# A change to a kernel

A Trainium2 kernel in raw Bass. Each change is traced through the code before it is run; then its result is given, and at the end why.

## The inputs

From the reference program:

~~~python
D_MODEL = 1024
BATCH = 1
SEQ = 256
DEPTH = 1
DEC_BATCH = 8
DEC_SEQ = 8
PAST_LEN = 2048
PAGE_SIZE = 128
N_MEM = 256
D_A = D_MODEL // 2
CONV_A = 3
D_B = D_MODEL // 2
CONV_B = 31
N_XHEADS = 4
XHEAD_DIM = D_MODEL // 8
D_X = N_XHEADS * XHEAD_DIM
N_BRANCH = 3
D_IN = 3 * D_A + 2 * D_B + D_X + N_BRANCH * D_MODEL
N_EXPERTS = 32
TOP_K = 4
D_FF = D_MODEL
SWIGLU_LIMIT = 7.0
SWIGLU_ALPHA = 1.702
MOE_BLOCK = 128
EPS = 1e-5
kernel_name = 'hybrid_gatedconv_conformer_memxattn_moe_step'
_drawn_inputs = setup_inputs
def setup_inputs(seed: int = 0) -> dict:
    key = jax.random.key(seed)
    ks = jax.random.split(key, 40)
    D = D_MODEL
    L = DEPTH
    def nrm(k, shape, scale):
        return scale * jax.random.normal(k, shape, jnp.float32)
    return {
        'x_prompt': nrm(ks[0], (BATCH, SEQ, D), 1.0),
        'x_sample': nrm(ks[1], (DEC_BATCH, DEC_SEQ, D), 1.0),
        'mem_prompt': nrm(ks[2], (BATCH, N_MEM, D), 1.0),
        'state_conv_a': nrm(ks[3], (L, DEC_BATCH, CONV_A - 1, D_A), 1.0),
        'state_conv_b': nrm(ks[4], (L, DEC_BATCH, CONV_B - 1, D_B), 0.5),
        'cache_mem_k': nrm(ks[5], (L, DEC_BATCH, N_MEM, N_XHEADS, XHEAD_DIM), 1.0),
        'cache_mem_v': nrm(ks[6], (L, DEC_BATCH, N_MEM, N_XHEADS, XHEAD_DIM), 1.0),
        'norm_mix': 1.0 + nrm(ks[7], (L, D), 0.02),
        'w_in': nrm(ks[8], (L, D, D_IN), D ** -0.5),
        'w_conv_a': nrm(ks[9], (L, CONV_A, D_A), CONV_A ** -0.5),
        'w_out_a': nrm(ks[10], (L, D_A, D), D_A ** -0.5),
        'w_conv_b': nrm(ks[11], (L, CONV_B, D_B), CONV_B ** -0.5),
        'b_conv_b': nrm(ks[12], (L, D_B), 0.02),
        'ln_conv_b_g': 1.0 + nrm(ks[13], (L, D_B), 0.02),
        'ln_conv_b_b': nrm(ks[14], (L, D_B), 0.02),
        'w_out_b': nrm(ks[15], (L, D_B, D), D_B ** -0.5),
        'norm_mem': 1.0 + nrm(ks[16], (L, D), 0.02),
        'w_mem_kv': nrm(ks[17], (L, D, 2 * D_X), D ** -0.5),
        'w_out_x': nrm(ks[18], (L, D_X, D), D_X ** -0.5),
        'w_o': nrm(ks[19], (L, D, D), D ** -0.5),
        'norm_ffn': 1.0 + nrm(ks[20], (L, D), 0.02),
        'w_router': nrm(ks[21], (L, D, N_EXPERTS), D ** -0.5),
        'b_router': nrm(ks[22], (L, N_EXPERTS), 0.01),
        'w_gu': nrm(ks[23], (L, N_EXPERTS, D, 2 * D_FF), D ** -0.5),
        'b_gu': nrm(ks[24], (L, N_EXPERTS, 2 * D_FF), 0.01),
        'w_dn': nrm(ks[25], (L, N_EXPERTS, D_FF, D), D_FF ** -0.5),
        'b_dn': nrm(ks[26], (L, N_EXPERTS, D), 0.01),
        'norm_final': 1.0 + nrm(ks[27], (D,), 0.02),
    }
def setup_inputs(seed=0):
    import zlib
    import numpy as np
    out = dict(_drawn_inputs(seed))
    spreads = {}
    factors = {'ln_conv_b_b': 2.735,
     'norm_mem': 2.854,
     'b_router': 3.011,
     'b_gu': 8.0,
     'b_dn': 8.0,
     'norm_final': 9.64,
     'ln_conv_b_g': 2.717}
    for name, (base, spread) in spreads.items():
        noise = np.random.default_rng([zlib.crc32(name.encode()), seed]).standard_normal(out[name].shape)
        drawn = base * np.exp(spread * noise) if base else spread * noise
        out[name] = __import__('jax').numpy.asarray(drawn.astype(out[name].dtype))
    for name, factor in factors.items():
        out[name] = (out[name] * factor).astype(out[name].dtype)
    return out
~~~

## The kernel

This version passes the check below. Parts that the changes do not touch are left out, as marked.

~~~python
import concourse.bass as bass
from concourse import mybir
from contextlib import ExitStack
F32 = mybir.dt.float32
I32 = mybir.dt.int32
U32 = mybir.dt.uint32
ALU = mybir.AluOpType
ACT = mybir.ActivationFunctionType
AX = mybir.AxisListType
P = 128
D = 1024
KT = D // P
SEQ = 256
NS, LS = 8, 8
T = SEQ + NS * LS
TT = 3
ROWS = [P, P, T - 2 * P]
# ... lines 18 to 22 left out
NE, TOPK = 32, 4
# ... lines 24 to 26 left out
WIN, BLK = 128, 64
WINDOWS = -(-T // WIN)
RING = 8
SKIP = 1 << 22
# ... lines 31 to 41 left out
STREAM = [(0, c) for c in range(4)]
# ... lines 43 to 45 left out
AT = {ec: m for m, ec in enumerate(STREAM)}
# ... lines 47 to 72 left out
def program(nc, a, o, ctx):
    def sb(name, shape, dt=F32):
        return ctx.enter_context(nc.sbuf_tensor(name, shape, dt))
    def sem(name):
        return ctx.enter_context(nc.semaphore(name))
    ring = sb("ring", [P, SLOTS, 4096])
    X = sb("X", [P, TT, D])
    XN = sb("XN", [P, TT, D])
    arena = sb("arena", [P, 19872])
    PS = ctx.enter_context(nc.psum_tensor("PS", [P, 8, 512], F32))
    def view(at, *dims):
        n = 1
        for d in dims:
            n *= d
        v = arena[:, at:at + n]
        names = "abcdef"[:len(dims)]
        if len(dims) > 1:
            v = v.rearrange(f"p ({' '.join(names)}) -> p {' '.join(names)}",
                            **{names[i]: dims[i] for i in range(1, len(dims))})
        return v
# ... lines 93 to 102 left out
    memx = view(10208, 2, D)
# ... lines 104 to 106 left out
    nmixB = view(12768, D)
# ... lines 108 to 110 left out
    junk = view(16864, D)
# ... lines 112 to 117 left out
    xnf = XN[:, :, :].rearrange("p a b -> p (a b)")
    oT = xnf[:, 0:HEADS * T].rearrange("p (h t) -> p h t", h=HEADS)
    kTs = xnf[:, HEADS * T:HEADS * T + D].rearrange("p (h m) -> p h m", h=HEADS)
    oRows = xnf[:, HEADS * T + D:HEADS * T + D + HD]
    xf = X[:, :, :].rearrange("p a b -> p (a b)")
# ... lines 123 to 138 left out
    cntf = view(9792, NE)
    cnti = view(9824, NE).bitcast(I32)
    maxf = view(9856, 2)
# ... lines 142 to 151 stand in the diff
    ZI = [view(12320 + 2 * NE * i, 2, NE).bitcast(I32) for i in range(2)]
    h2T = view(12768, 2, KT, P)
    slots = view(14816, TT, TOPK, P)
    hot = view(17120, 2, P)
    spare = [view(10208, 2 * D), view(12768, 2 * D)]
# ... lines 157 to 163 stand in the diff
    XG = [view(15328, D), view(18400, D)]
    Zs = view(16352, 2, 512)
    bias = view(17376, 2, 512)
    spread = XN[:, 2, :].rearrange("p (g n) -> p g n", g=2)
    nffnB = view(18400, D)
    final = XN
    ident = sb("ident", [P, P])
    ones = sb("ones", [P, P])
    onesC = sb("onesC", [P, P])
    before = sb("before", [P, P])
# ... lines 174 to 176 left out
    worth = sb("worth", [P, TT, TOPK, 2])
    skip = sb("skip", [P, 1])
    CW = sb("CW", [P, CT, CA + CB + 3])
# ... lines 180 to 187 left out
    WB, WA, BB, LG, LB = 0, CB, CB + CA, CB + CA + 1, CB + CA + 2
# ... lines 189 to 194 left out
    loaded = [sem(f"loaded{i}") for i in range(SLOTS)]
    x_rows = [sem(f"x_rows{tt}") for tt in range(TT)]
    nmix_in, mem_in, small_in, state_in, x_again = (
        sem(s) for s in ("nmix_in", "mem_in", "small_in", "state_in", "x_again"))
    low_in = [sem(f"low_in{i}") for i in range(RING - SLOTS)]
    keys_in = [sem(f"keys_in{i}") for i in range(4)]
    outs, consts = sem("outs"), sem("consts")
    x_normed, mem_normed = sem("x_normed"), sem("mem_normed")
    xt_done, xt_read, mt_done, mt_read = sem("xt_done"), sem("xt_read"), sem("mt_done"), sem("mt_read")
    st_in_done, st_in_read = sem("st_in_done"), sem("st_in_read")
    z_done, z_read, pool_mul = sem("z_done"), sem("z_read"), sem("pool_mul")
    kv_done, kv_read, kt_done, kt_read = sem("kv_done"), sem("kv_read"), sem("kt_done"), sem("kt_read")
    so_packed, so_done, so_read = sem("so_packed"), sem("so_done"), sem("so_read")
    dve_chain, act_chain = sem("dve_chain"), sem("act_chain")
    convb_done, conva_done = sem("convb_done"), sem("conva_done")
    mean_done, centred, squared, var_done, ln_std, ln_scaled, branchB = (
        sem(s) for s in ("mean_done", "centred", "squared", "var_done", "ln_std", "ln_scaled", "branchB"))
    sc_done, mx_ready, exp_done, p_ready = sem("sc_done"), sem("mx_ready"), sem("exp_done"), sem("p_ready")
    pt_done, pt_read, o_done, o_read = sem("pt_done"), sem("pt_read"), sem("o_done"), sem("o_read")
    o_rows_read, o_turned = sem("o_rows_read"), sem("o_turned")
    kts_done, kts_read = sem("kts_done"), sem("kts_read")
    y_done, gated, merged_ready, wo_done, x2_ready = (
        sem(s) for s in ("y_done", "gated", "merged_ready", "wo_done", "x2_ready"))
    ffn_sq, ffn_normed, ht_done, ht_read, logits_done = (
        sem(s) for s in ("ffn_sq", "ffn_normed", "ht_done", "ht_read", "logits_done"))
    top_ready, exp4, masks_ready, pos_done, cnt_done, cnt_ready, hot_ready = (
# ... lines 221 to 238 stand in the diff
    w_kv = a["w_mem_kv"][0].rearrange("(p k) n -> p k n", p=P)
    w_o = a["w_o"][0].rearrange("(t p) n -> p t n", p=P)
    wgu = a["w_gu"][0].rearrange("e (p k) n -> e p k n", p=P)
# ... lines 242 to 248 left out
    def moe_ring(m, k):
        s = moe_slot(m)
        v = ring[:, s, :] if s < SLOTS else ring_low[:, s - SLOTS, :]
        return v.rearrange("p (k n) -> p k n", k=k)
# ... lines 253 to 256 left out
        if tt < 2:
            return PS[:, 6 + half, :].rearrange("p (k t) -> p k t", k=4)
        return PS[:, 2 + half, 0:256].rearrange("p (k t) -> p k t", k=4)
# ... lines 260 to 268 stand in the diff
    @block.sync
    def _(sp):
        for tt in range(2):
            sp.dma_start(X[:, tt, :], x_p[:, tt, :]).then_inc(x_rows[tt], 16)
        sp.dma_start(X[0:ROWS[2], 2, :], x_s).then_inc(x_rows[2], 16)
# ... lines 274 to 299 left out
        for n in range(NMIX):
# ... lines 301 to 303 left out
            if CHUNKS[n] == "gA0":
# ... lines 305 to 317 left out
                sp.dma_start(X[:, 0:2, :], x_p).then_inc(x_again, 16)
                sp.dma_start(X[0:ROWS[2], 2, :], x_s).then_inc(x_again, 16)
        def expert_chunk(m):
            e, c = STREAM[m]
            if c < 4:
                return sp.dma_start(moe_ring(m, 2), wgu[e, :, 2 * c:2 * c + 2, :])
            return sp.dma_start(moe_ring(m, 4), wdn[e, c - 4])
# ... lines 325 to 344 left out
        sp.wait_ge(cnt_ready, 1)
        most = sp.value_load(maxi[0:1, 0:1], min_val=0, max_val=T)
        def over_stream(w):
            sp.wait_ge(main["actT_ready"], NE * w)
# ... lines 349 to 355 left out
            sp.wait_ge(main["scattered"], 32 * NE * (w + 1))
        with sp.If(most > WIN):
            over_stream(1)
            with sp.If(most > 2 * WIN):
                over_stream(2)
                sp.nop()
# ... lines 362 to 372 stand in the diff
            sp.dma_start(y_p[:, tt, :], final[:, tt, :]).then_inc(outs, 16)
        sp.wait_ge(fin_out, 3)
        sp.dma_start(o["y_sample"].rearrange("s l d -> (s l) d"), final[0:ROWS[2], 2, :]).then_inc(outs, 16)
        sp.wait_ge(outs, 16 * 10)
    @block.gpsimd
    def _(pool):
        nc.gpsimd.memset(ident[:], 0.0)
# ... lines 380 to 382 left out
        nc.gpsimd.memset(ones[:], 1.0).then_inc(consts, 1)
        pool.wait_ge(consts, 1)
        nc.gpsimd.affine_select(out=ident[:], in_=ident[:], compare_op=ALU.not_equal, fill=1.0, base=0,
                                pattern=[[-1, P]], channel_multiplier=1).then_inc(consts, 1)
        nc.gpsimd.affine_select(out=before[:], in_=before[:], compare_op=ALU.is_gt, fill=0.0, base=0,
                                pattern=[[1, P]], channel_multiplier=-1)
        nc.gpsimd.iota(iota_e[:], [[1, NE]], base=0, channel_multiplier=0, allow_small_or_imprecise_dtypes=True)
        nc.gpsimd.iota(iota_r[:], [[512, NE]], base=512, channel_multiplier=0, allow_small_or_imprecise_dtypes=True)
# ... lines 391 to 398 stand in the diff
            pool.wait_ge(z_read, j + 1)
            t = tmp[:, j % 2, :]
            nc.gpsimd.tensor_tensor(dst_p, dst_p, t[:, 0:SEQ], ALU.mult)
            nc.gpsimd.tensor_tensor(dst_s, dst_s, t[:, SEQ:T].rearrange("p (s l) -> p s l", s=NS), ALU.mult) \
# ... lines 403 to 414 left out
        def gather(v, e):
            if NE * v + e > 1:
                pool.wait_ge(main["xt_turned"], NE * v + e - 1)
            nc.gpsimd.indirect_dma_start(
                out=XG[e % 2][:], out_offset=None, in_=h_rows,
# ... lines 420 to 437 stand in the diff
                    scatter(v, e - 3)
            for e in range(NE - 3, NE):
                scatter(v, e)
        pool.wait_ge(h_out, 48)
        window(0)
        pool.wait_ge(cnt_ready, 1)
        most = pool.value_load(maxi[0:1, 0:1], min_val=0, max_val=T)
        with pool.If(most > WIN):
            window(1)
            with pool.If(most > 2 * WIN):
                window(2)
# ... lines 449 to 452 left out
    def _(act):
# ... lines 454 to 464 left out
        act.wait_ge(consts, 1)
        for tt in range(TT):
            r = ROWS[tt]
            act.wait_ge(x_rows[tt], 16)
            link(nc.scalar.activation(junk[0:r, :], X[0:r, tt, :], ACT.Square, accum_out=ss[0:r, tt:tt + 1]))
            nc.scalar.activation(ss[0:r, tt:tt + 1], ss[0:r, tt:tt + 1], ACT.Sqrt, bias=eps[0:r, :],
                                 scale=1.0 / D).then_inc(ffn_sq, 1)
        for tt in range(TT):
            r = ROWS[tt]
            act.wait_ge(xt_done, 2 * tt + 2)
            nc.scalar.activation(hT[:, 4:8, tt * P:tt * P + r],
                                 PS[:, 2 * tt + 1, 0:4 * r].rearrange("p (k t) -> p k t", k=4), ACT.Copy) \
# ... lines 477 to 483 left out
        def mem_norm():
# ... lines 485 to 487 left out
            nc.scalar.activation(ss[:, 3:5], ss[:, 3:5], ACT.Sqrt, bias=eps[:], scale=1.0 / D).then_inc(ffn_sq, 1)
        def mem_turned():
            act.wait_ge(small_in, 16 * 8)
            for k in range(KT):
                act.wait_ge(mt_done, k + 1)
                nc.scalar.activation(memT[:, k, :], PS[:, 4 + k % 4, 0:MEM], ACT.Copy, scale=nmem[:, k:k + 1]) \
# ... lines 494 to 500 left out
        def split(dst_p, dst_s, z):
            nc.scalar.activation(dst_p, z[:, 0:SEQ], ACT.Copy)
# ... lines 503 to 521 left out
        for i in range(4):
            act.wait_ge(kv_done, i + 1)
            nc.scalar.activation(kvn[:, i % 2, i // 2, :], PS[:, 4 + i, :], ACT.Copy).then_inc(kv_read, 1)
# ... lines 525 to 528 left out
        for i, (dst, n) in enumerate(((outB[:, 0], 4 * PADB), (outB[:, 1], 4 * PADB), (outBp, PADB),
                                      (outA, NS * PADA), (outAp, PADA))):
            act.wait_ge(so_done, i + 1)
            nc.scalar.activation(dst[0:n, :], PS[0:n, 6 + i % 2, :], ACT.Copy).then_inc(so_read, 1)
        for h in range(HEADS):
            j, z = z_tile()
            nc.scalar.activation(qT[:, h, 0:T], z, ACT.Copy).then_inc(z_read, 1)
        for ct in range(CT):
            to_tmp(ACT.Copy, (pool_mul, 8 + max(ct - 1, 0)))
# ... lines 538 to 540 left out
        def exps(i, units, psum, dst):
            for u in range(units):
                last = nc.scalar.activation(dst[:, u, :], psum[:, u * MEM:(u + 1) * MEM], ACT.Exp,
                                            bias=mx[:, i, u:u + 1], scale=SC, accum_out=sm[:, i, u:u + 1])
# ... lines 545 to 550 left out
        for h in range(HEADS):
# ... lines 552 to 554 left out
            nc.scalar.activation(pT[:, h % 2].rearrange("p m t -> p (m t)"), PS[:, 4 + h, :], ACT.Copy) \
                .then_inc(pt_read, 1)
        act.wait_ge(ln_scaled, 1)
        for ct in range(CT):
            nc.scalar.activation(convB[:, ct, :], convB[:, ct, :], ACT.Silu, bias=CW[:, ct, LB:LB + 1],
                                 scale=CW[:, ct, LG:LG + 1]).then_inc(branchB, 1)
# ... lines 561 to 564 left out
        def keys_t(s):
            act.wait_ge(kts_done, s + 1)
            act.wait_ge(sc_done, HEADS + s)
            nc.scalar.activation(kTs[:].rearrange("p h m -> p (h m)"), PS[:, 4:6, :].rearrange("p a b -> p (a b)"),
                                 ACT.Copy).then_inc(kts_read, 1)
# ... lines 570 to 574 left out
        def sample_pt(s):
# ... lines 576 to 578 left out
            nc.scalar.activation(pT[:, s % 2].rearrange("p m t -> p (m t)")[:, 0:MEM], PS[:, 7, 0:MEM], ACT.Copy) \
# ... lines 580 to 595 left out
        act.dma_start(nffnB[:], a["norm_ffn"].partition_broadcast(P)).then_inc(nffn_in, 16)
        for q in range(4):
            act.dma_start(bias[32 * q:32 * q + 32], b_gu[:, :, q // 2, :]).then_inc(bias_in, 16)
# ... lines 599 to 604 stand in the diff
            link(nc.scalar.activation(junk2[0:r, :], X[0:r, tt, :], ACT.Square, accum_out=ss[0:r, tt:tt + 1]))
            nc.scalar.activation(ss[0:r, tt:tt + 1], ss[0:r, tt:tt + 1], ACT.Sqrt, bias=eps[0:r, :],
                                 scale=1.0 / D).then_inc(ffn_sq, 1)
        def turned(tt):
            r = ROWS[tt]
            for half in range(2) if tt == 2 else (1,):
                act.wait_ge(ht_done, 2 * tt + half + 1)
                nc.scalar.activation(h2T[:, tt % 2, 4 * half:4 * half + 4, 0:r], turn_half(tt, half), ACT.Copy) \
# ... lines 613 to 625 left out
        def move_tokens(v, e):
            act.wait_ge(main["xt_turned"], NE * v + e + 1)
            nc.scalar.activation(xT[:].rearrange("p k t -> p (k t)"), PS[:, 6:8, :].rearrange("p a b -> p (a b)"),
                                 ACT.Copy).then_inc(main["xT_ready"], 1)
        def move_out(v, e):
# ... lines 631 to 637 stand in the diff
            for e in range(NE):
                act.wait_ge(main["g_ready"], NE * v + e + 1)
                nc.scalar.activation(sbuf[:], gbuf[:], ACT.Sigmoid, scale=ALPHA).then_inc(main["sig_done"], 1)
                if e + 1 < NE:
                    move_tokens(v, e + 1)
                elif v == 0:
                    act.wait_ge(gt_done, 1)
                    nc.scalar.activation(GT[0:NE, :], PS[0:NE, 7, 0:T], ACT.Copy).then_inc(gt_ready, 1)
                if e >= 1:
                    move_out(v, e - 1)
                act.wait_ge(main["ta_done"], NE * v + e + 1)
                nc.scalar.activation(actT[:].rearrange("p b j t -> p b (j t)"), PS[:, 6:8, :], ACT.Copy) \
                    .then_inc(main["actT_ready"], 1)
            move_out(v, NE - 1)
        act.wait_ge(first_done, 1)
        nc.scalar.activation(xT[:].rearrange("p k t -> p (k t)"), PS[:, 0:2, :].rearrange("p a b -> p (a b)"), ACT.Copy) \
            .then_inc(first_copied, 1)
        for tt in range(TT):
            r = ROWS[tt]
            act.wait_ge(top_ready, tt + 1)
            nc.scalar.activation(EX[0:r, tt, :], L[0:r, tt, :], ACT.Exp, bias=ss[0:r, 4 + tt:5 + tt]).then_inc(exp4, 1)
# ... lines 659 to 667 stand in the diff
            act.wait_ge(main["gathered1"], 16 * (NE // 2) * (w + 1))
            act.wait_ge(main["scattered"], 32 * NE * (w + 1))
        with act.If(most > WIN):
            over_window(1)
            with act.If(most > 2 * WIN):
                over_window(2)
                act.nop()
            act.nop()
        act.nop()
# ... lines 677 to 683 stand in the diff
                                 scale=1.0 / D).then_inc(ffn_sq, 1)
    @block.vector
    def _(dve):
# ... lines 687 to 693 left out
        link(nc.vector.memset(skip[0:64, :], float(SKIP)))
        link(nc.vector.memset(skip[64:128, :], float(SKIP + 1)))
        dve.wait_ge(nmix_in, 16)
        def norm_x(tt):
            r = ROWS[tt]
            dve.wait_ge(ffn_sq, tt + 1)
            link(nc.vector.reciprocal(rstd[0:r, tt:tt + 1], ss[0:r, tt:tt + 1]))
            nc.vector.scalar_tensor_tensor(XN[0:r, tt, :], X[0:r, tt, :], rstd[0:r, tt:tt + 1], nmixB[0:r, :],
                                           ALU.mult, ALU.mult).then_inc(x_normed, 1)
        def x_turned(tt):
            r = ROWS[tt]
# ... lines 705 to 715 left out
        for mt in range(2):
            nc.vector.tensor_scalar(memx[:, mt, :], memx[:, mt, :], rstd[:, 3 + mt:4 + mt], None, ALU.mult) \
# ... lines 718 to 731 left out
        dve.wait_ge(consts, 3)
        dve.wait_ge(st_in_read, 4)
        def conv(width, ext, zs, out, w0, pad, ct, bias_col, done):
            prev = None
            out_s = out[:, ct, SEQ:T].rearrange("p (s l) -> p s l", s=NS)
            for t in range(width):
                wt = CW[:, ct, w0 + t:w0 + t + 1]
                for dst, src in ((out[:, ct, 0:SEQ], ext[:, ct, t:t + SEQ]), (out_s, zs[:, :, t:t + LS])):
                    if t >= 1:
                        dve.wait_ge(dve_chain, chain[0] - 1)
                    if t == 0:
                        if bias_col is None:
                            ins = nc.vector.tensor_scalar(dst, src, wt, None, ALU.mult)
                        else:
                            ins = nc.vector.tensor_scalar(dst, src, wt, bias_col, ALU.mult, ALU.add)
# ... lines 747 to 762 left out
        def maxima(i, units, psum):
            dve.wait_ge(sc_done, i + 1)
            link(nc.vector.tensor_reduce(mx[:, i, 0:units], psum, AX.X, ALU.max))
            nc.vector.tensor_scalar(mx[:, i, 0:units], mx[:, i, 0:units], -SC, None, ALU.mult).then_inc(mx_ready, 1)
# ... lines 767 to 785 left out
        def gate_tile(g):
# ... lines 787 to 792 left out
            else:
                if g > 8:
                    dve.wait_ge(merged_ready, g - 8)
                nc.vector.tensor_tensor(tmp2[:], PS[:, 2 + g % 2, 0:T], tmp[:, g % 2, :], ALU.mult).then_inc(gated, 1)
                dve.wait_ge(gated, g + 1)
                nc.vector.tensor_tensor(merged[:, m, :], merged[:, m, :], tmp2[:], ALU.add).then_inc(merged_ready, 1)
# ... lines 799 to 824 left out
        def add_x(tt):
            r = ROWS[tt]
            dve.wait_ge(wo_done, tt + 1)
            if tt < 2:
                x = X[:, tt, :].rearrange("p (a b) -> p a b", a=2)
                nc.vector.tensor_tensor(x, PS[:, 2 * tt:2 * tt + 2, :], x, ALU.add).then_inc(x2_ready, 1)
# ... lines 831 to 835 left out
        def norm(tt):
# ... lines 837 to 840 left out
            for i in range(parts):
                k0, k1 = i * KT // parts, (i + 1) * KT // parts
                nc.vector.scalar_tensor_tensor(
# ... lines 844 to 846 left out
                    ALU.mult, ALU.mult).then_inc(ffn_normed, 1)
# ... lines 848 to 851 left out
        def choose(tt):
# ... lines 853 to 858 left out
            link(nc.vector.tensor_tensor(hits[0:r], iota_e[0:r, None, :].to_broadcast([r, TOPK, NE]),
                                         idxf[0:r, tt, 0:TOPK, None].to_broadcast([r, TOPK, NE]), ALU.is_equal))
            link(nc.vector.tensor_reduce(M[0:r, tt, :], hits[0:r].rearrange("p j e -> p e j"), AX.X, ALU.add))
            dve.sem_inc(masks_ready, 1)
            nc.vector.tensor_scalar(ss[0:r, 4 + tt:5 + tt], top[0:r, tt, 0:1], -1.0, None, ALU.mult) \
                .then_inc(top_ready, 1)
        def list_slots(tt, where):
            r = ROWS[tt]
            nc.vector.tensor_tensor(entries[0:r, tt], picks[0:r, tt, :, None, :].to_broadcast([r, TOPK, 2, NE]),
                                    worth[0:r, tt, :, :, None].to_broadcast([r, TOPK, 2, NE]), ALU.mult)
            nc.vector.tensor_tensor(slots[0:r, tt], iota_s[0:r, None, :].to_broadcast([r, TOPK, WIN]),
                                    where[0:r, tt, 0:TOPK, None].to_broadcast([r, TOPK, WIN]), ALU.is_equal) \
                .then_inc(main["listed"], 1)
        def counts():
# ... lines 873 to 875 left out
            link(nc.vector.tensor_reduce(maxf[:, 0:1], cntf[:], AX.X, ALU.max))
            nc.vector.tensor_copy(maxi[:, 0:1], maxf[:, 0:1]).then_inc(cnt_ready, 1)
        def order(tt):
            r = ROWS[tt]
            dve.wait_ge(pos_done, tt + 1)
            bank, col = (6, tt * NE) if tt < 2 else (4, 0)
            link(nc.vector.tensor_tensor(R[0:r, tt, :], PS[0:r, bank, col:col + NE], M[0:r, tt, :], ALU.mult))
            nc.vector.tensor_scalar(hot[0:r, tt % 2, :], iota_s[0:r, :], 512.0, R[0:r, tt, 0:1], ALU.add, ALU.is_equal) \
# ... lines 884 to 888 left out
            nc.vector.tensor_tensor(picks[0:r, tt], R[0:r, tt, None, :].to_broadcast([r, TOPK, NE]),
                                    R8[0:r, tt, 0:TOPK, None].to_broadcast([r, TOPK, NE]), ALU.is_equal)
# ... lines 891 to 893 left out
        def fetch_list(v):
            dve.wait_ge(main["table_done"], v + 1)
            nc.vector.tensor_scalar(TG[min(v, 1)], PS[:, 7, 0:NE], float(SKIP), None, ALU.add) \
                .then_inc(main["tg_ready"], 1)
            nc.vector.tensor_copy(rowdest, PS[:, 7, NE:2 * NE]).then_inc(main["dest_ready"], 1)
        def row_list(v):
            dve.wait_ge(main["moved"], v + 1)
            nc.vector.tensor_scalar(ZI[min(v, 1)], PS[:, 5, 128:128 + 2 * NE].rearrange("p (b e) -> p b e", b=2),
                                    skip[:, 0:1], None, ALU.add).then_inc(main["zi_ready"], 1)
# ... lines 903 to 917 left out
        dve.wait_ge(main["xt_turned"], 1)
        dve.wait_ge(first_copied, 1)
        first = xT[:].rearrange("p k t -> p (k t)")
# ... lines 921 to 926 stand in the diff
            link(nc.vector.tensor_tensor(gpick[0:r, tt], picks[0:r, tt],
                                         EX[0:r, tt, None, :].to_broadcast([r, TOPK, NE]), ALU.mult))
# ... lines 929 to 938 stand in the diff
                nc.vector.stream_shuffle(spread, bias[:], mask=[e] * 32).then_inc(main["spread_ready"], 1)
                dve.wait_ge(main["spread_ready"], n)
                dve.wait_ge(main["gu_done"], n)
                if n == 1:
                    row_list(0)
                g_bias, u_bias = (spread[:, i:i + 1, :].to_broadcast([P, 2, 512]) for i in range(2))
                nc.vector.tensor_tensor(gbuf[:], PS[:, 0:2, :], g_bias, ALU.add).then_inc(main["g_added"], 1)
                nc.vector.tensor_tensor(ubuf[:], PS[:, 2:4, :], u_bias, ALU.add).then_inc(main["gu_read"], 1)
                dve.wait_ge(main["g_added"], n)
                nc.vector.tensor_scalar(gbuf[:], gbuf[:], LIMIT, None, ALU.min).then_inc(main["g_ready"], 1)
                dve.wait_ge(main["gu_read"], n)
                nc.vector.tensor_scalar(ubuf[:], ubuf[:], LIMIT, -LIMIT, ALU.min, ALU.max) \
                    .then_inc(main["u_clipped"], 1)
                dve.wait_ge(main["g_ready"], n)
                dve.wait_ge(main["u_clipped"], n)
                nc.vector.scalar_tensor_tensor(ubuf[:], ubuf[:], 1.0, gbuf[:], ALU.add, ALU.mult) \
                    .then_inc(main["prod"], 1)
                dve.wait_ge(main["prod"], n)
                dve.wait_ge(main["sig_done"], n)
# ... lines 958 to 965 stand in the diff
            dve.wait_ge(bd_done, tt + 1)
            for h in range(2):
# ... lines 968 to 979 stand in the diff
            dve.wait_ge(main["shifted"], w)
            for tt in range(TT):
# ... lines 982 to 987 stand in the diff
            with dve.If(most > 2 * WIN):
                over_window(2)
# ... lines 990 to 1004 stand in the diff
            dve.wait_ge(ffn_sq, 7 + tt + 1)
            link(nc.vector.reciprocal(rstd[0:r, tt:tt + 1], ss[0:r, tt:tt + 1]))
            nc.vector.scalar_tensor_tensor(final[0:r, tt, :], X[0:r, tt, :], rstd[0:r, tt:tt + 1], normfin[0:r, :],
                                           ALU.mult, ALU.mult).then_inc(fin_out, 1)
    @block.tensor
    def _(pe):
        mm = nc.tensor.matmul
        def tr(out, in_):
            n = in_.shape[0]
            return nc.tensor.transpose(out, in_, ident[0:n, 0:n])
        pe.wait_ge(consts, 3)
        for tt in range(TT):
            r = ROWS[tt]
            pe.wait_ge(x_normed, tt + 1)
            for k in range(KT):
                c = (k % 4) * r
                last = tr(PS[:, 2 * tt + k // 4, c:c + r], XN[0:r, tt, k * P:(k + 1) * P])
                if k % 4 == 3:
                    last.then_inc(xt_done, 1)
        def turn_memory():
            pe.wait_ge(mem_normed, 2)
            for k in range(KT):
                if k >= 4:
                    pe.wait_ge(mt_read, k - 3)
                for mt in range(2):
                    last = tr(PS[:, 4 + k % 4, mt * P:(mt + 1) * P], memx[:, mt, k:D:KT])
# ... lines 1031 to 1052 left out
        def z_tile(n, m):
# ... lines 1054 to 1058 left out
            for k in range(KT):
                last = mm(PS[:, j % 2, 0:T], w[:, k, m * P:(m + 1) * P], hT[:, k, :], start=k == 0, stop=k == KT - 1)
# ... lines 1061 to 1234 left out
        def out_proj(tt, ks):
            r = ROWS[tt]
            for k in ks:
                w = slot(chunk(f"wo{k // 4}"), 4)
                for half in range(2):
                    dst = PS[:, 2 * tt + half, :] if tt < 2 else PS[64 * half:64 * half + r, 4, :]
                    last = mm(dst, merged[:, k, tt * P:tt * P + r], w[:, k % 4, half * 512:(half + 1) * 512],
                              start=k == 0, stop=k == KT - 1)
            return last
        def turn_rows(tt):
            r = ROWS[tt]
# ... lines 1246 to 1249 left out
            for k in range(KT):
                if k % 4 == 0:
                    pe.wait_ge(ffn_normed, (1, 2, 3 + k // 4)[tt])
                last = tr(turn_half(tt, k // 4)[:, k % 4, :], XN[0:r, tt, k * P:(k + 1) * P])
                if k % 4 == 3:
                    last.then_inc(ht_done, 1)
        def logits(tt):
            r = ROWS[tt]
            out = PS[0:r, 5, tt * NE:(tt + 1) * NE]
            mm(out, ones[0:1, 0:r], br[0:1, :], start=True, stop=False)
            pe.wait_ge(ht_read, 2 * (tt + 1))
            for k in range(KT):
                last = mm(out, h2T[:, tt % 2, k, 0:r], wr[:, k, :], start=False, stop=k == KT - 1)
            last.then_inc(logits_done, 1)
        def positions(tt):
            r = ROWS[tt]
            pe.wait_ge(x2_ready, 2 if tt < 2 else 3)
            out = PS[0:r, 6, tt * NE:(tt + 1) * NE] if tt < 2 else PS[0:r, 4, 0:NE]
            mm(out, ones[0:1, 0:r], iota_r[0:1, :], start=True, stop=False)
            for t0 in range(tt):
                mm(out, ones[:, 0:r], M[:, t0, :], start=False, stop=False)
            pe.wait_ge(masks_ready, tt + 1)
            mm(out, before[0:r, 0:r], M[0:r, tt, :], start=False, stop=True).then_inc(pos_done, 1)
        def first_tokens(tiles, bank):
            pe.wait_ge(hot_ready, tiles[-1] + 1)
            for k in range(KT):
                for tt in tiles:
                    r = ROWS[tt]
                    last = mm(PS[:, bank + k // 4, (k % 4) * P:(k % 4 + 1) * P], XN[0:r, tt, k * P:(k + 1) * P],
                              hot[0:r, tt % 2, :], start=tt == tiles[0], stop=tt == tiles[-1])
            return last
        def count(tiles):
            for tt in tiles:
                r = ROWS[tt]
                pe.wait_ge(masks_ready, tt + 1)
                last = mm(PS[:, 7, P:P + NE], ones[0:r, :], M[0:r, tt, :], start=tt == 0, stop=tt == TT - 1)
            return last
        def table_part(v, tt):
            r = ROWS[tt]
            pe.wait_ge(main["listed"], TT * v + tt + 1)
            for j in range(TOPK):
# ... lines 1291 to 1296 stand in the diff
                for h in range(2):
                    c = 128 + NE * b
                    last = mm(PS[64 * h:64 * h + 64, 5, c:c + NE], ident[:, b * BLK:(b + 1) * BLK], rowdest,
                              start=True, stop=True)
            last.then_inc(main["moved"], 1)
# ... lines 1302 to 1318 left out
        first_tokens([2], 2).then_inc(main["xt_turned"], 1)
        def first_list():
            for tt in range(TT):
                last = table_part(0, tt)
            last.then_inc(main["table_done"], 1)
        def turn_tokens(v, e):
            pe.wait_ge(main[f"gathered{e % 2}"], 16 * ((NE // 2) * v + e // 2 + e % 2))
            rows = XG[e % 2]
            if NE * v + max(e - 1, 0):
                pe.wait_ge(main["actT_ready"], NE * v + max(e - 1, 0))
            for k in range(KT):
                last = tr(PS[:, 6 + k // 4, (k % 4) * WIN:(k % 4 + 1) * WIN], rows[:, k * P:(k + 1) * P])
            last.then_inc(main["xt_turned"], 1)
        def second_block(v, count, products):
# ... lines 1333 to 1335 left out
            with pe.If(count > BLK):
                products(1)
        def slots_used(v, e):
            if v == 0:
                return pe.value_load(cnti[0:1, e:e + 1], min_val=0, max_val=T)
        def gate_up(v, e):
            count = slots_used(v, e)
            for c in range(4):
                m = AT[(e, c)]
                await_chunk(v, m)
                def products(b):
                    for kk in range(2):
                        k = 2 * c + kk
                        for g in range(2):
                            for h in range(2):
                                last = mm(PS[64 * h:64 * h + 64, 2 * g + b, :], xT[:, k, b * BLK:(b + 1) * BLK],
                                          (spare[kk] if m == BONUS else moe_ring(m, 2)[:, kk])
                                          [:, g * D + h * 512:g * D + (h + 1) * 512],
# ... lines 1354 to 1367 left out
        def down(v, e):
            count = slots_used(v, e)
            for c in range(2):
                m = AT[(e, 4 + c)]
                await_chunk(v, m)
                def products(b):
                    for j in range(4):
                        for h in range(2):
                            last = mm(PS[64 * h:64 * h + 64, 4 + b, :], actT[:, b, j, c * BLK:(c + 1) * BLK],
                                      moe_ring(m, 4)[:, j, h * 512:(h + 1) * 512], start=c == 0 and j == 0,
# ... lines 1378 to 1386 left out
        def turn_gates():
            pe.wait_ge(dense_ready, 1)
            pe.wait_ge(main["actT_ready"], NE - 1)
            for tt in range(TT):
                r = ROWS[tt]
                last = tr(PS[0:NE, 7, tt * P:tt * P + r], GD[0:r, tt, :])
            last.then_inc(gt_done, 1)
# ... lines 1394 to 1403 stand in the diff
            last.then_inc(bd_done, 1)
        def window(v):
            if v:
                turn_tokens(v, 0)
            for e in range(NE):
                n = NE * v + e
                pe.wait_ge(main["xT_ready"], n + 1)
                if n:
                    pe.wait_ge(main["gu_read"], n)
# ... lines 1413 to 1420 stand in the diff
                    pe.wait_ge(main["actT_ready"], n)
                    if n > 1:
                        pe.wait_ge(main["zs_ready"], n - 1)
                    down(v, e - 1)
# ... lines 1425 to 1449 stand in the diff
                pe.wait_ge(main["zs_ready"], 2 * NE)
                over_window(2)
# ... lines 1452 to 1457 stand in the diff
        "norm_final"]
_OUTS = [("y_prompt", (1, SEQ, D)), ("y_sample", (NS, LS, D)), ("new_a_prompt", (1, 1, PADA, CH)),
         ("new_b_prompt", (1, 1, PADB, CH)), ("new_k", (1, 1, MEM, HEADS, HD)), ("new_v", (1, 1, MEM, HEADS, HD)),
         ("new_a_sample", (1, NS, PADA, CH)), ("new_b_sample", (1, NS, PADB, CH))]
def kernel(**inputs):
# ... lines 1463 to 1468 left out
    for name in _INS:
        x = _np.ascontiguousarray(inputs[name])
        arrays[f"in_{name}"] = x
        ins[name] = nc.dram_tensor(f"in_{name}", x.shape, _mybir.dt.from_np(x.dtype), kind="ExternalInput").ap()
    for name, shape in _OUTS:
        outs[name] = nc.dram_tensor(f"out_{name}", shape, _mybir.dt.float32, kind="ExternalOutput").ap()
# ... lines 1475 to 1477 left out
~~~

## The check

Each version is built for the chip and then run in the instruction-level simulator with its race detector on. The run must end, and the outputs must be finite and agree with the reference within bounds. A version can fail by a data race, a semaphore race, a deadlock, NaN or inf, wrong values, a read of memory that it has not written, or a refusal by the build. The simulator fills memory that was never written with NaN and refuses most reads of bytes that still belong to an earlier tile.

## Change 1, to the kernel above

~~~diff
--- before.py
+++ after.py
@@ -142,10 +142,11 @@
     maxi = view(9858, 2).bitcast(I32)
     gsel = view(9860, TT, TOPK)
     gden = view(9872, TT)
-    gates = view(9876, TT, TOPK)
     GD = view(9888, TT, NE)
     hits = view(9984, TOPK, NE)
     rowdest = view(10112, NE)
+    rowgate = view(10144, NE)
+    ZG = view(19808, 2, NE)
     gbuf = view(10208, 2, 512)
     ubuf = view(11232, 2, 512)
     TG = [view(12256 + NE * i, NE).bitcast(I32) for i in range(2)]
@@ -157,7 +158,7 @@
     entries = view(16352, TT, TOPK, 2, NE)
     junk2 = view(8192, D)
     GT = XN[:, 1, 0:T]
-    gpick = view(14816, TT, TOPK, NE)
+    gpick = XN[:, 1, T:T + TT * TOPK * NE].rearrange("p (t j e) -> p t j e", t=TT, j=TOPK)
     picks = view(19424, TT, TOPK, NE)
     sbuf = view(12768, 2, 512)
     actT = view(13792, 2, 4, P)
@@ -221,18 +222,17 @@
         sem(s) for s in ("top_ready", "exp4", "masks_ready", "pos_done", "cnt_done", "cnt_ready", "hot_ready"))
     first_done, first_copied = sem("first_done"), sem("first_copied")
     nffn_in, bias_in, h_out = (sem(s) for s in ("nffn_in", "bias_in", "h_out"))
-    gates_ready, summed = (sem(s) for s in ("gates_ready", "summed"))
+    gates_ready, summed, y_set, y_in = (sem(s) for s in ("gates_ready", "summed", "y_set", "y_in"))
     bdn_in, dense_ready, gt_done, gt_ready, bd_done, bd_added = (
         sem(s) for s in ("bdn_in", "dense_ready", "gt_done", "gt_ready", "bd_done", "bd_added"))
-    yr_in = [sem(f"yr_in{i}") for i in range(TOPK)]
     fin_in, fin_out = sem("fin_in"), sem("fin_out")
     names = ("chunk_used", "spread_ready", "g_added", "u_clipped", "gathered0", "gathered1", "xt_turned", "xT_ready", "gu_done", "g_ready", "gu_read", "sig_done",
              "prod", "act_ready", "ta_done", "actT_ready", "dn_done", "zs_ready", "scattered",
-             "shifted", "listed", "table_done", "tg_ready", "dest_ready", "moved", "zi_ready")
+             "gates_moved", "gates_spread", "zg_ready", "gates_kept", "shifted", "listed", "table_done", "tg_ready", "dest_ready", "moved", "zi_ready")
     main = {s: sem(s) for s in names}
     bonus_in = sem("bonus_in")
     h_rows = nc.dram_tensor("h_rows", (T, D), F32, kind="Internal").ap()
-    y_rows = nc.dram_tensor("y_rows", (TOPK * T, D), F32, kind="Internal").ap()
+    y_rows = nc.dram_tensor("y_rows", (T, D), F32, kind="Internal").ap()
     y_half = y_rows.rearrange("r (h c) -> (r h) c", h=2)
     b_gu = a["b_gu"][0].rearrange("e (g h n) -> e g h n", g=2, h=2)
     w_in = a["w_in"][0].rearrange("(k p) n -> p k n", p=P)
@@ -260,9 +260,6 @@
     def moe_loaded(m):
         s = moe_slot(m)
         return loaded[s] if s < SLOTS else low_in[s - SLOTS]
-    def yr(r):
-        m = AT[(NE - 1, r)]
-        return moe_ring(m, 4)[:, 0:TT, :]
     normfin = moe_ring(AT[(NE - 1, 0)], 4)[:, TT, :]
     bdn = XN[:, 0, :]
     block = ctx.enter_context(nc.Block())
@@ -362,11 +359,9 @@
             sp.nop()
         sp.nop()
         sp.dma_start(normfin, a["norm_final"].partition_broadcast(P)).then_inc(fin_in, 16)
-        for r in range(TOPK):
-            sp.wait_ge(main["scattered"], 32 * (NE - TOPK + r + 1))
-            sp.dma_start(yr(r)[:, 0:2, :], y_rows[r * T:r * T + 2 * P, :].rearrange("(t p) d -> p t d", p=P)) \
-                .then_inc(yr_in[r], 16)
-            sp.dma_start(yr(r)[0:ROWS[2], 2, :], y_rows[r * T + 2 * P:(r + 1) * T, :]).then_inc(yr_in[r], 16)
+        sp.wait_ge(main["scattered"], 32 * NE)
+        sp.dma_start(X[:, 0:2, :], y_rows[0:2 * P, :].rearrange("(t p) d -> p t d", p=P)).then_inc(y_in, 16)
+        sp.dma_start(X[0:ROWS[2], 2, :], y_rows[2 * P:T, :]).then_inc(y_in, 16)
         y_p = o["y_prompt"][0].rearrange("(t p) d -> p t d", p=P)
         for tt in range(2):
             sp.wait_ge(fin_out, tt + 1)
@@ -391,8 +386,8 @@
         nc.gpsimd.iota(iota_s[:], [[1, WIN]], base=0, channel_multiplier=0, allow_small_or_imprecise_dtypes=True)
         nc.gpsimd.iota(worth[:, :, :, 0], [[P, TT], [0, TOPK]], base=-SKIP, channel_multiplier=1,
                        allow_small_or_imprecise_dtypes=True)
-        nc.gpsimd.iota(worth[:, :, :, 1], [[2 * P, TT], [-2 * T, TOPK]], base=2 * T * (TOPK - 1) - SKIP,
-                       channel_multiplier=2, allow_small_or_imprecise_dtypes=True).then_inc(consts, 1)
+        nc.gpsimd.iota(worth[:, :, :, 1], [[2 * P, TT], [0, TOPK]], base=-SKIP, channel_multiplier=2,
+                       allow_small_or_imprecise_dtypes=True).then_inc(consts, 1)
         nc.gpsimd.memset(extA[:, :, 0:PADA], 0.0)
         nc.gpsimd.memset(extB[:, :, 0:PADB], 0.0).then_inc(consts, 1)
         def product(j, dst_p, dst_s, k):
@@ -420,18 +415,21 @@
                 in_offset=bass.IndirectOffsetOnAxis(ap=TG[min(v, 1)][:, e:e + 1], axis=0),
                 bounds_check=T - 1, oob_is_err=False).then_inc(main[f"gathered{e % 2}"], 16)
         def scatter(v, e):
+            if v == 0 and e == 0:
+                pool.wait_ge(y_set, 48)
             pool.wait_ge(main["zs_ready"], NE * v + e + 1)
             for b in range(2):
                 nc.gpsimd.indirect_dma_start(
                     out=y_half, out_offset=bass.IndirectOffsetOnAxis(ap=ZI[min(v, 1)][:, b, e:e + 1], axis=0),
                     in_=Zs[:, b, :], in_offset=None,
-                    bounds_check=2 * TOPK * T - 1, oob_is_err=False).then_inc(main["scattered"], 16)
+                    bounds_check=2 * T - 1, oob_is_err=False, compute_op=ALU.add).then_inc(main["scattered"], 16)
         def window(v):
             pool.wait_ge(main["tg_ready"], v + 1)
             if v:
                 gather(v, 0)
             gather(v, 1)
             pool.wait_ge(main["zi_ready"], v + 1)
+            pool.wait_ge(main["gates_moved"], v + 1)
             for e in range(2, NE):
                 gather(v, e)
                 if e >= 3:
@@ -599,6 +597,7 @@
         def keep_rows(tt):
             rows = h_rows[tt * P:tt * P + ROWS[tt], :]
             act.dma_start(rows, XN[0:ROWS[tt], tt, :]).then_inc(h_out, 16)
+            act.dma_start(y_rows[tt * P:tt * P + ROWS[tt], :], X[0:ROWS[tt], tt, :]).then_inc(y_set, 16)
         def norm(tt):
             r = ROWS[tt]
             act.wait_ge(x2_ready, tt + 1)
@@ -631,7 +630,10 @@
             act.wait_ge(main["dn_done"], NE * v + e + 1)
             if NE * v + e:
                 act.wait_ge(main["scattered"], 32 * (NE * v + e))
-            nc.scalar.activation(Zs[:], PS[:, 4:6, :], ACT.Copy).then_inc(main["zs_ready"], 1)
+            if e == 0:
+                act.wait_ge(main["zg_ready"], v + 1)
+            nc.scalar.activation(Zs[:, 0, :], PS[:, 4, :], ACT.Copy, scale=ZG[:, 0, e:e + 1])
+            nc.scalar.activation(Zs[:, 1, :], PS[:, 5, :], ACT.Copy, scale=ZG[:, 1, e:e + 1]).then_inc(main["zs_ready"], 1)
         def window(v):
             if v:
                 move_tokens(v, 0)
@@ -659,9 +661,9 @@
         act.wait_ge(h_out, 48)
         act.wait_ge(main["xt_turned"], 1)
         act.dma_start(bdn[0:NE, :], a["b_dn"][0]).then_inc(bdn_in, 16)
-        window(0)
         act.wait_ge(cnt_ready, 1)
         most = act.value_load(maxi[0:1, 0:1], min_val=0, max_val=T)
+        window(0)
         def over_window(w):
             window(w)
             act.wait_ge(main["gathered0"], 16 * ((NE // 2) * (w + 1) - 1))
@@ -677,7 +679,7 @@
         link(nc.scalar.activation(ss[:, 7:8], eps[:], ACT.Sqrt))
         for tt in range(TT):
             r = ROWS[tt]
-            act.wait_ge(summed, (TOPK - 1) * TT + tt + 1)
+            act.wait_ge(summed, tt + 1)
             link(nc.scalar.activation(gbuf[0:r].rearrange("p a b -> p (a b)"), X[0:r, tt, :], ACT.Square,
                                       accum_out=ss[0:r, tt:tt + 1]))
             nc.scalar.activation(ss[0:r, tt:tt + 1], ss[0:r, tt:tt + 1], ACT.Sqrt, bias=eps[0:r, :],
@@ -921,6 +923,8 @@
         nc.vector.tensor_tensor(first, PS[:, 2:4, :].rearrange("p a b -> p (a b)"), first, ALU.add) \
             .then_inc(main["xT_ready"], 1)
         fetch_list(0)
+        dve.wait_ge(main["xt_turned"], 1)
+        dve.wait_ge(h_out, 48)
         for tt in range(TT):
             r = ROWS[tt]
             dve.wait_ge(exp4, tt + 1)
@@ -929,10 +933,17 @@
             link(nc.vector.tensor_reduce(gsel[0:r, tt, :], gpick[0:r, tt], AX.X, ALU.add))
             link(nc.vector.tensor_reduce(gden[0:r, tt:tt + 1], gsel[0:r, tt, :], AX.X, ALU.add))
             link(nc.vector.reciprocal(gden[0:r, tt:tt + 1], gden[0:r, tt:tt + 1]))
-            nc.vector.tensor_scalar(gates[0:r, tt, :], gsel[0:r, tt, :], gden[0:r, tt:tt + 1], None, ALU.mult)
+            nc.vector.tensor_scalar(gpick[0:r, tt], gpick[0:r, tt], gden[0:r, tt:tt + 1], None, ALU.mult)
             last = nc.vector.scalar_tensor_tensor(GD[0:r, tt, :], EX[0:r, tt, :], gden[0:r, tt:tt + 1], M[0:r, tt, :],
                                                   ALU.mult, ALU.mult)
         last.then_inc(dense_ready, 1)
+        def keep_gates(v):
+            dve.wait_ge(main["gates_moved"], v + 1)
+            nc.vector.tensor_copy(rowgate, PS[:, 5, 256:256 + NE]).then_inc(main["gates_kept"], 1)
+        def spread_gates(v):
+            dve.wait_ge(main["gates_spread"], v + 1)
+            nc.vector.tensor_copy(ZG[:], PS[:, 5, 320:320 + 2 * NE].rearrange("p (b e) -> p b e", b=2)) \
+                .then_inc(main["zg_ready"], 1)
         def window(v):
             for e in range(NE):
                 n = NE * v + e + 1
@@ -958,8 +969,13 @@
                 grouped = [t[:].rearrange("p b (q j) -> p b j q", j=4) for t in (ubuf, sbuf)]
                 nc.vector.tensor_tensor(gbuf[:].rearrange("p b (j q) -> p b j q", j=4), *grouped, ALU.mult) \
                     .then_inc(main["act_ready"], 1)
+                if n == 1:
+                    keep_gates(0)
+                    spread_gates(0)
         dve.wait_ge(h_out, 48)
         dve.wait_ge(bias_in, 64)
+        dve.wait_ge(cnt_ready, 1)
+        most = dve.value_load(maxi[0:1, 0:1], min_val=0, max_val=T)
         window(0)
         def add_bias(tt):
             r = ROWS[tt]
@@ -968,12 +984,7 @@
                 x = X[0:r, tt, h * 512:(h + 1) * 512]
                 src = PS[:, 2 * tt + h, :] if tt < 2 else PS[64 * h:64 * h + r, 6, :]
                 last = nc.vector.tensor_tensor(x, src, x, ALU.add)
-            last.then_inc(bd_added, 1)
-        for tt in range(TT):
-            add_bias(tt)
-        dve.wait_ge(bd_added, TT)
-        dve.wait_ge(cnt_ready, 1)
-        most = dve.value_load(maxi[0:1, 0:1], min_val=0, max_val=T)
+            last.then_inc(summed, 1)
         def over_window(w):
             dve.wait_ge(main["scattered"], 32 * NE * w)
             nc.vector.tensor_scalar(slotw[:], slotf[:], -float(WIN * w), None, ALU.add).then_inc(main["shifted"], 1)
@@ -982,6 +993,8 @@
                 list_slots(tt, slotw)
             fetch_list(w)
             row_list(w)
+            keep_gates(w)
+            spread_gates(w)
             window(w)
         with dve.If(most > WIN):
             over_window(1)
@@ -990,15 +1003,9 @@
                 dve.nop()
             dve.nop()
         dve.nop()
-        for r in range(TOPK):
-            j = TOPK - 1 - r
-            dve.wait_ge(yr_in[r], 32)
-            for tt in range(TT):
-                n = ROWS[tt]
-                if r:
-                    dve.wait_ge(summed, (r - 1) * TT + tt + 1)
-                nc.vector.scalar_tensor_tensor(X[0:n, tt, :], yr(r)[0:n, tt, :], gates[0:n, tt, j:j + 1], X[0:n, tt, :],
-                                               ALU.mult, ALU.add).then_inc(summed, 1)
+        dve.wait_ge(y_in, 32)
+        for tt in range(TT):
+            add_bias(tt)
         dve.wait_ge(fin_in, 16)
         for tt in range(TT):
             r = ROWS[tt]
@@ -1291,6 +1298,23 @@
                 last = mm(PS[:, 7, 0:2 * NE], slots[0:r, tt, j, :], entries[0:r, tt, j].rearrange("p x e -> p (x e)"),
                           start=tt == 0 and j == 0, stop=tt == TT - 1 and j == TOPK - 1)
             return last
+        def gate_table(v):
+            pe.wait_ge(dense_ready, 1)
+            pe.wait_ge(main["listed"], TT * (v + 1))
+            for tt in range(TT):
+                r = ROWS[tt]
+                for j in range(TOPK):
+                    last = mm(PS[:, 5, 256:256 + NE], slots[0:r, tt, j, :], gpick[0:r, tt, j, :],
+                              start=tt == 0 and j == 0, stop=tt == TT - 1 and j == TOPK - 1)
+            last.then_inc(main["gates_moved"], 1)
+        def move_gates(v):
+            pe.wait_ge(main["gates_kept"], v + 1)
+            for b in range(2):
+                for h in range(2):
+                    c = 320 + NE * b
+                    last = mm(PS[64 * h:64 * h + 64, 5, c:c + NE], ident[:, b * BLK:(b + 1) * BLK], rowgate,
+                              start=True, stop=True)
+            last.then_inc(main["gates_spread"], 1)
         def move_dest(v):
             pe.wait_ge(main["dest_ready"], v + 1)
             for b in range(2):
@@ -1394,10 +1418,8 @@
         def bias_sum(tt):
             r = ROWS[tt]
             if tt == 0:
-                pe.wait_ge(main["gu_read"], NE)
+                pe.wait_ge(gt_ready, 1)
                 pe.wait_ge(bdn_in, 16)
-            if tt == 2:
-                pe.wait_ge(main["actT_ready"], NE)
             for half in range(2):
                 dst = PS[:, 2 * tt + half, :] if tt < 2 else PS[64 * half:64 * half + r, 6, :]
                 last = mm(dst, GT[0:NE, tt * P:tt * P + r], bdn[0:NE, half * 512:(half + 1) * 512], start=True, stop=True)
@@ -1413,8 +1435,12 @@
                 gate_up(v, e)
                 if n == 0:
                     move_dest(0)
+                if n == 1:
+                    move_gates(0)
                 if e + 1 < NE:
                     turn_tokens(v, e + 1)
+                    if n == 0:
+                        gate_table(0)
                 elif v == 0:
                     turn_gates()
                 if e:
@@ -1425,25 +1451,21 @@
                 if v == 0 and e == NE - 1:
                     pe.wait_ge(gt_ready, 1)
                 turn_act(v, e)
-            if v == 0:
-                bias_sum(0)
             pe.wait_ge(main["actT_ready"], NE * (v + 1))
             pe.wait_ge(main["zs_ready"], NE * (v + 1) - 1)
             down(v, NE - 1)
-            if v == 0:
-                bias_sum(1)
-                bias_sum(2)
         pe.wait_ge(cnt_ready, 1)
+        most = pe.value_load(maxi[0:1, 0:1], min_val=0, max_val=T)
         window(0)
-        most = pe.value_load(maxi[0:1, 0:1], min_val=0, max_val=T)
         def over_window(w):
             for tt in range(TT):
                 last = table_part(w, tt)
             last.then_inc(main["table_done"], 1)
             move_dest(w)
+            gate_table(w)
+            move_gates(w)
             window(w)
         with pe.If(most > WIN):
-            pe.wait_ge(bd_added, TT)
             pe.wait_ge(main["zs_ready"], NE)
             over_window(1)
             with pe.If(most > 2 * WIN):
@@ -1452,6 +1474,8 @@
                 pe.nop()
             pe.nop()
         pe.nop()
+        for tt in range(TT):
+            bias_sum(tt)
 _INS = ["x_prompt", "x_sample", "mem_prompt", "state_conv_a", "state_conv_b", "cache_mem_k", "cache_mem_v",
         "norm_mix", "w_in", "w_conv_a", "w_out_a", "w_conv_b", "b_conv_b", "ln_conv_b_g", "ln_conv_b_b", "w_out_b",
         "norm_mem", "w_mem_kv", "w_out_x", "w_o", "norm_ffn", "w_router", "b_router", "w_gu", "b_gu", "w_dn", "b_dn",
~~~

### Trace

1. The diff, hunk by hunk.
- Views: `gates` goes. `rowgate` is at 10144 (32 words), `ZG` at 19808 (64 words), and `gpick` moves to `XN[:, 1, 320:704]`.
- Semaphores: `y_set`, `y_in` and four gate semaphores arrive; `yr_in` (4) goes. `y_rows` shrinks to (T, D).
- sync: the eight `yr` loads become two loads of `y_rows` into X.
- gpsimd: `worth[..., 1]` becomes 2*token - SKIP. `scatter` accumulates after `y_set`. `window` waits on `gates_moved`.
- scalar: `keep_rows` also stores X. `move_out` scales by `ZG`. `value_load` moves before `window(0)`, and the `summed` wait becomes `tt + 1`.
- vector: waits before `gpick`, in-place scaling, `keep_gates`, `spread_gates`, and `add_bias` moved to the end.
- tensor: `gate_table` and `move_gates` on bank 5; `bias_sum` moved to the end.

2. Space. `rowdest` ends at 10144, `rowgate` ends at 10176 and `gbuf` starts at 10208. `picks` is 19424 + 384 = 19808, so `ZG` covers 19808..19871 of 19872. `XG[1]` ends at 19424. `GT` uses XN columns 0..319 and `gpick` uses 320..703. Earlier views in omitted lines cannot be checked. Among the printed views, no new one overlaps a live one.

3. Is `gpick` written over live XN? The last readers are `first_tokens` and the h_rows stores. `dve.wait_ge(main["xt_turned"], 1)` follows the last `first_tokens`, and `dve.wait_ge(h_out, 48)` covers all three stores. The scaling reads `gden` after a `link`. PE reads `gpick` after `dense_ready`, attached to a later instruction on VectorE's FIFO queue. Closed.

4. Destination indices. The entry is 2t - SKIP, and `row_list` adds SKIP + h, giving 2t + h, at most 639. The bound is `2 * T - 1` = 639. An unused slot sums to 0 and becomes SKIP or SKIP + 1, which is skipped. The magnitudes stay below 2^24, so fp32 is exact.

5. Accumulation. The Trainium skill's DMA page warns that repeated indices in one DMA lose additions, and that an accumulate beside any other access of the same bytes can lose a write. Within one expert each token appears once, so b=0 and b=1 name different rows. Across experts the same token recurs up to four times. Scatter(0, e) waits `zs_ready` e+1, and `move_out(0, e)` first waits `scattered` 32*e. For e=1 that is 32, for e=16 it is 512 and for e=31 it is 992: every earlier increment. The accumulates of different experts are therefore serial.

6. Seed of `y_rows`. Rows 0..127, 128..255 and 256..319 are stored, `y_set` reaches 48, and scatter(0,0) waits for 48. X holds the residual; its bias addition now comes after the reload. The exact point of the `keep_rows` calls is omitted, but `norm(tt)` on ScalarE waits `x2_ready`. sync overwrites X after `scattered` 1024, which includes the `y_set` wait. `y_in` reaches 32 from two loads and DVE waits for the full 32. Closed.

7. Gate values. `slots` is one-hot in the slot position for (token, j), and `gpick[token, j, e]` is pick*EX/sum. Their product summed over tokens and j gives the gate at (slot, expert). `move_gates` uses the same `ident` halves as `move_dest`, so partition 64h+i of `ZG[:, b]` is slot 64b+i, which is Zs's layout. A per-partition scale with a Copy activation is legal on ScalarE; `mem_turned` has the same form.

8. `slots` against XG[0]: slots are 14816..16351 and XG[0] is 15328..16351. In window 0 only gather(0,1) precedes the wait, and it writes XG[1]. gather(0,2) follows `gates_moved` 1. In window 1, though, gather(1,0) precedes `gates_moved` 2 while `gate_table(1)` still reads `slots`. That is a real hazard when `most > WIN`. The mean load is 320*4/32 = 40 and 128 is required; with near-unit random logits and a bias of about 0.03 this branch should not run.

9. Bank 5, first trip. `move_dest(0)` writes 128..191, and DVE's `row_list(0)` reads it after `moved` 1. PE goes on to `turn_tokens(0, 1)`, which waits only on `gathered1`, then `gate_table(0)` writes 256..287. Does anything order it after the read? `dense_ready` and `listed` are both earlier, so no wait does. The bytes are disjoint, but the PSUM page warns that any same bank × quadrant overlap in time collides. Eight 128x128 fp32 transposes lie between, while DVE has one 64-column read waiting only on `moved` and `gu_done`. Overlap in time is unlikely, though only timing prevents it.

10. Bank 5, second trip. `keep_gates` gives `gates_kept`, then PE writes 320..383 and signals `gates_spread`. DVE copies to `ZG`. PE next reaches `down(0, 0)`, with `actT_ready` 1 and no `zs_ready` wait since n=1. `actT_ready` 1 comes from `act_ready` 1, before `keep_gates`, so it does not cover the `ZG` copy. Block b=0 writes bank 4. Block b=1 writes all of bank 5, but inside `pe.If(count > BLK)`, so only if expert 0 has more than 64 tokens. Mean 40 with a deviation near 6 makes that improbable. From n=2 on, `zs_ready` 1 implies `zg_ready`.

11. Deadlock. PE n=0: `gate_up`, `move_dest`, `turn_tokens(0,1)` (gather already issued), `gate_table` (`dense_ready` precedes DVE's window). Pool then passes `gates_moved`. DVE signals `act_ready` 1 before `keep_gates`, so `turn_act(0,0)` proceeds. PE n=1: `xT_ready` 2 comes from `move_tokens(0,1)`, which needs `xt_turned` 2 and stands behind ScalarE's wait for `g_ready` 1; then `move_gates`, and DVE resumes. ScalarE's wait on `zg_ready` 1 comes in iteration 1 after `g_ready` 2, which DVE gives after `spread_gates`. No cycle.

12. End. `bias_sum` writes banks 0..3 and 6. The dropped `gu_read` wait is covered by `actT_ready` 32 before the last `down`, which follows DVE's reads of banks 0..3 and ScalarE's read of banks 6 and 7. Bank 6 is read at partitions 0..63 and 64..127 as written. `bd_done` reaches 3 before `final` overwrites XN, so `bdn` and `GT` are free. `summed` reaches 3, matching `tt + 1`. The removed `bd_added` wait had only the early bias as its purpose.

13. Unused second blocks: ScalarE copies bank 5 with a zero gate, and its rows are skipped by index. Bank 5 held finite earlier data from `sample_keys`, the logits, `move_dest` and the gates.

14. Weighing. The faults sit behind `most > WIN` (step 8) and an expert-0 count above 64 (step 10); the bank-5 neighbouring access (step 9) has disjoint bytes and a wide time gap. The riskiest access on the executed path is the accumulating scatter, closed by `act.wait_ge(main["scattered"], 32 * (NE * v + e))`. A pass is expected, with a bank-5 race as the main alternative.

Verdict before the run: it passes the check (chance of passing: 73 in 100).

### Result

The version failed with a data race.

~~~text
PsumBankConflict: PSUM bank conflict (core 0): DVE READ(PS) and the earlier PE WRITE(PS) both use PSUM bank 5, partitions 0-31, and nothing orders them: the earlier instruction is PE instruction #1017 and engine DVE is only synchronized with PE instructions through #1003.
Prior Instruction I-7736 :  PE Matmult out=[dt.float32@PS_set+2816:[[4096, 128], [1, 32]]] in=[dt.float32@XN_set+1504:[[3072, 128], [1, 32]], dt.float32@arena_set+15456:[[19872, 128], [1, 128]]] start_tensor_calc=False stop_tensor_calc=False tile_size=(128, 128) tile_position=(0, 0) 
Current Instruction I-4856 : DVE TensorScalarPtr wait:S[moved]>=1 out=[dt.int32@arena_set+12320:[[19872, 128], [1, 64]]] in=[dt.float32@PS_set+2688:[[4096, 128], [1, 64]], dt.float32@skip_set:[[1, 128], [1, 1]]] op0=AluOpType.add reverse0=False op1=AluOpType.bypass reverse1=False apply_transpose=False is_tensor_scalar_addr=False is_scalar_tensor_tensor=False is_tensor_tensor_scan=False negate_second_output=False  update:S[zi_ready]++1
~~~

## Trying a fix

Step 9 found this: PE #1017 is `gate_table(0)` writing PS+2816, bank 5, against the `row_list(0)` read at PS+2688; DVE is synchronized only through #1003. The writer must wait for `zi_ready`. Steps 8 and 10 hold likewise and need `gates_moved` and `zg_ready` waits.

~~~diff
--- before.py
+++ after.py
@@ -427,4 +427,5 @@
             pool.wait_ge(main["tg_ready"], v + 1)
             if v:
+                pool.wait_ge(main["gates_moved"], v + 1)
                 gather(v, 0)
             gather(v, 1)
@@ -1302,4 +1303,5 @@
             pe.wait_ge(dense_ready, 1)
             pe.wait_ge(main["listed"], TT * (v + 1))
+            pe.wait_ge(main["zi_ready"], v + 1)
             for tt in range(TT):
                 r = ROWS[tt]
@@ -1448,4 +1450,6 @@
                     if n > 1:
                         pe.wait_ge(main["zs_ready"], n - 1)
+                    else:
+                        pe.wait_ge(main["zg_ready"], 1)
                     down(v, e - 1)
                 if v == 0 and e == NE - 1:
~~~

`zi_ready` orders the bank 5 read before `gate_table`; `zg_ready` does the same before the first `down`. `row_list(0)` needs only `moved` and `gu_done`, both issued earlier, and `spread_gates(0)` needs `move_gates(0)`, also earlier, so no cycle forms. The pool wait guards `slots` in later windows and depends on no gather of its window. No space is added. The remaining risk is a hidden fault in the accumulating scatters or the moved bias sums. Chance of passing: 82 in 100.

The patched version passed the check.

The run confirms that a wait on `zi_ready` orders the bank 5 read before `gate_table(0)`; no chip run was made. The cure gives up PE's overlap with that read. The `zg_ready` and Pool waits match steps 10 and 8, but no run tested them alone. "needs only `moved` and `gu_done`" is false: VectorE also waits for `h_out`, `bias_in`, `cnt_ready` and `spread_ready` first. That `gu_done` is issued earlier rests on left-out lines.

## Why change 1 failed

The rule comes from the check's message and the Trainium skill's PSUM page: two engines on one bank and quadrant need ordering, even with disjoint columns. Before the change, PE's next printed write to bank 5 was block 1 of `down(0, 0)`, behind `actT_ready` 1, which follows `row_list(0)` through ScalarE's wait for `g_ready` 1.

A chip can be harmed too: when the accesses coincide, that page gives status 1004 and mostly wrong data for the reader. No chip run is shown, so whether they coincide there is not known.

The trace in hindsight. Step 9 wrote "no wait does", then dropped the pair with "Overlap in time is unlikely, though only timing prevents it". Its "waiting only on `moved` and `gu_done`" was also false: `row_list(0)` sits in VectorE's window behind `stream_shuffle` and the `spread_ready` and `gu_done` waits, so the read need not come soon after `moved`. The check rejects unordered use of one bank and quadrant by two engines, so step 9's own finding was enough to forecast the failure.

Step 14 repeated the error with "disjoint bytes and a wide time gap".

The hazards of steps 10 and 8 are closed in the patched version: PE waits for `zg_ready` before `down(0, 0)`, and Pool waits for `gates_moved` before `gather(1, 0)`. Neither branch is shown to run.

To carry over. When a change adds an access to a PSUM bank and quadrant that another engine also reads or writes, look for a wait that orders the two accesses, whatever the columns. If only elapsed time separates the two, count it as a bank conflict.
